# Two mixer and MLP layers, then S5 and forget-gate attention

A Trainium2 kernel in Tile, and a series of changes to it. Each change is traced through the code, then its result is given.

The weights follow `plan` as halves: `load_to` brings them in on `nc.sync` through `raw` tiles, and `pump` either splits a half into F32R `wh` and `wl` tiles or accumulates an ada vector in `ada_block`. Matmul passes such as `g_tok` and `g_feat` take one pair of half tiles at a time, sum into `gbank` PSUM tiles and call `done()`, which steps the generator at the head of each queue once through `tick` and then pumps more weights. Attention, gating, mLSTM and the S5 tables are such generators, so their instructions are emitted between the weight passes. Most activations share one tag in `p_slot`, short-lived ones share `p_mid`, and the framework orders reads, writes and slot reuse from the emitted order.

## The inputs

The reference program's inputs, by name, type and shape:

~~~text
x: float32 [1, 256, 2048]
c: float32 [1, 2048]
w_ada: float32 [2, 2048, 12288]
b_ada: float32 [2, 12288]
g_pre_mix: float32 [2, 2048]
g_post_mix: float32 [2, 2048]
g_pre_mlp: float32 [2, 2048]
g_post_mlp: float32 [2, 2048]
w_in: float32 [2, 2048, 4616]
conv_w: float32 [2, 4, 1024]
conv_b: float32 [2, 1024]
b_i: float32 [2, 4]
b_f: float32 [2, 4]
g_mlstm_head: float32 [2, 4, 256]
g_attn_out: float32 [2, 1024]
attn_sinks: float32 [2, 16]
w_out: float32 [2, 2048, 2048]
w_up: float32 [2, 2048, 8192]
w_down: float32 [2, 8192, 2048]
norm_pre_2: float32 [2, 2048]
norm_post_2: float32 [2, 2048]
s5_w_in_2: float32 [1, 2048, 4096]
s5_a_re_2: float32 [1, 128, 64]
s5_a_im_2: float32 [1, 128, 64]
s5_log_dt_2: float32 [1, 128]
s5_b_re_2: float32 [1, 128, 64, 16]
s5_b_im_2: float32 [1, 128, 64, 16]
s5_c_re_2: float32 [1, 128, 16, 64]
s5_c_im_2: float32 [1, 128, 16, 64]
s5_d_2: float32 [1, 2048]
s5_w_glu_2: float32 [1, 2048, 2048]
s5_b_glu_2: float32 [1, 2048]
s5_w_out_2: float32 [1, 2048, 2048]
kv_norm_2: float32 [2048]
kv_w_2: float32 [2048, 4112]
kv_b_f_2: float32 [16]
fox_w_in_2: float32 [1, 2048, 4096]
fox_w_out_2: float32 [1, 2048, 2048]
~~~

## The kernel

This version passes the check below. Parts that the changes do not touch are left out, as marked.

~~~python
from collections import deque
from contextlib import ExitStack
import concourse.bass as bass
import concourse.tile as tile
from concourse import mybir
from concourse._compat import with_exitstack
F32 = mybir.dt.float32
F32R = mybir.dt.float32r
AF = mybir.ActivationFunctionType
ALU = mybir.AluOpType
AX = mybir.AxisListType
D = 2048
KT = 16
EPS = 1e-6
NEG = -1e30
SLOT = 1028
RAW_BUFS = 5
W_BUFS = 7
N_MID = 9
N_SLOT = 18
STAG = 6
ADA_DELAY = 4
def shaped(v, shape):
    if len(shape) == 3:
        return v.rearrange("p (a b) -> p a b", b=shape[2])
    if len(shape) == 4:
        return v.rearrange("p (a b c) -> p a b c", b=shape[2], c=shape[3])
    if len(shape) == 5:
        return v.rearrange("p (a b c d) -> p a b c d", b=shape[2], c=shape[3], d=shape[4])
    return v
def flat(a):
    return a.rearrange("p a b -> p (a b)")
class Net:
    def __init__(self, ctx, tc, A, plan):
        self.ctx, self.tc, self.nc, self.A = ctx, tc, tc.nc, A
        self.plan = [it + (j,) for it in plan for j in range(2)]
        pool = lambda name, bufs, **k: ctx.enter_context(tc.tile_pool(name=name, bufs=bufs, **k))
        PS = dict(space=bass.MemoryType.PSUM)
        self.p_const = pool("const", 1)
        self.p_raw = pool("raw", RAW_BUFS)
        self.p_w = pool("w", W_BUFS)
        self.p_slot = pool("slot", N_SLOT)
        self.p_mid = pool("mid", N_MID)
        self.p_tab = pool("tab", 3)
# ... lines 45 to 54 left out
        self.dma_at = 0
        self.proc_at = 0
        self.raws = deque()
        self.halves = deque()
        self.made = 0
        self.used = 0
        self.slack = 1
        self.later = []
        self.ada_pend = deque()
        self.ada_state = {}
        self.bg = deque()
        self.side = deque()
        self.lanes = [self.bg, self.side]
        self.on_scale = None
    def y_pool(self, h=False):
        if self.yctx is not None:
            self.yctx.close()
        self.yctx = self.ctx.enter_context(ExitStack())
        self.p_y = self.yctx.enter_context(
            self.tc.tile_pool(name="h" if h else "y", bufs=1 if h else 4, reuse_waits="tile"))
    def const(self, name, shape):
        t = self.p_const.tile(shape, F32, name=name, tag=name)
        self.nc.sync.dma_start(out=t, in_=self.A[name])
        return t
    def const_set(self, name, shape, v):
        t = self.p_const.tile(shape, F32, name=name, tag=name)
        self.nc.gpsimd.memset(t, v)
        return t
    def slot(self, shape, dt=F32, name="s", pool=None):
        n = 1
        for s in shape[1:]:
            n *= s
        assert n <= SLOT, shape
        pool = pool or self.p_slot
        t = pool.tile([128, SLOT], dt, name=name, tag="slot")
        return shaped(t[:, :n], shape)
    def wide(self, name, pool=None):
        ts = [self.slot([128, 1024], name=name, pool=pool) for _ in range(2)]
        return lambda n: ts[n // 2][:, (n % 2) * 512:(n % 2) * 512 + 512]
    def mid(self, w=512, name="mid", shape=None):
        t = self.p_mid.tile([128, 512], F32, name=name, tag="mid")
        return shaped(t[:, :w], shape) if shape else t[:, :w]
    def bank(self, name="pm"):
        return self.ps_m.tile([128, 512], F32, name=name, tag="pm")
    def gbank(self):
        return self.ps_g.tile([128, 512], F32, name="pg", tag="pg")
    def stat(self, w, name):
        return self.p_st.tile([128, w], F32, name=name, tag=name)
    def load_x(self, src=None):
        src = src or self.dx
        self.x = [self.wide("x") for _ in range(2)]
        for t in range(2):
            for h in range(2):
                pair = self.x[t]
                for n in (2 * h, 2 * h + 1):
                    self.nc.sync.dma_start(out=pair(n), in_=src[t][:, n * 512:(n + 1) * 512])
    def store_x(self, t, dst):
        for n in range(4):
            self.nc.gpsimd.dma_start(out=dst[t][:, n * 512:(n + 1) * 512], in_=self.x[t](n))
    def new_dx(self):
        self.dx = [self.p_dram.tile([128, D], F32, name="dx", tag=f"dx{t}") for t in range(2)]
    def pump(self):
        while self.proc_at < len(self.plan):
            it = self.plan[self.proc_at]
            if it[0] == "w" and self.made + 1 > self.used + W_BUFS - self.slack:
                break
            self.load_to(self.proc_at + RAW_BUFS)
            raw = self.raws.popleft()
            if it[0] == "w":
                self.split(raw)
            else:
                self.ada_block(it, raw)
            self.proc_at += 1
        self.load_to(self.proc_at + RAW_BUFS)
    def load_to(self, n):
        while self.dma_at < min(n, len(self.plan)):
            it = self.plan[self.dma_at]
            r = self.p_raw.tile([128, 1024], F32, name="raw", tag="raw")
            j = it[4]
            self.nc.sync.dma_start(out=r, in_=self.A[it[1]][it[2], it[3]][:, j * 1024:(j + 1) * 1024])
            self.raws.append(r)
            self.dma_at += 1
    def split(self, raw):
        nc = self.nc
        wh = self.p_w.tile([128, 1024], F32R, name="wh", tag="wh")
        wl = self.p_w.tile([128, 1024], F32R, name="wl", tag="wl")
# ... lines 141 to 144 left out
    def take(self):
        if not self.halves:
            self.pump()
        return self.halves.popleft()
    def done(self):
        self.tick()
        now, self.later = self.later, []
        for d, fn in now:
            if d <= 0:
                fn()
            else:
                self.later.append((d - 1, fn))
        self.used += 1
        self.pump()
    def tick(self):
        for q in self.lanes:
            while q:
                try:
                    next(q[0])
                    break
                except StopIteration:
                    q.popleft()
    def defer(self, d, fn):
        self.later.append((d, fn))
    def drain(self, q=None):
        q = self.bg if q is None else q
        while q:
            for _ in q.popleft():
                pass
    def ada_setup(self):
# ... lines 175 to 178 left out
        th = self.stat(KT, "cth")
        nc.scalar.activation(out=th, in_=c, func=AF.Tanh, scale=0.5)
        self.cact = self.p_const.tile([128, KT], F32, name="cact", tag="cact")
        nc.vector.scalar_tensor_tensor(out=self.cact, in0=th, scalar=1.0, in1=c, op0=ALU.add, op1=ALU.mult)
        nc.vector.tensor_scalar(out=self.cact, in0=self.cact, scalar1=0.5, scalar2=None, op0=ALU.mult)
    def ada_block(self, it, raw):
        nc = self.nc
        _, name, n, kb, h = it
        if kb == 0 and h == 0:
            while len(self.ada_pend) >= 2:
                self.ada_run()
            self.ada_acc = self.mid(name="acc")
        acc = self.ada_acc
        for j in range(2):
            s = raw[:, j * 512:(j + 1) * 512]
            i = kb * 4 + h * 2 + j
            c = self.cact[:, i:i + 1]
            if i == 0:
                nc.vector.tensor_scalar(out=acc, in0=s, scalar1=c, scalar2=None, op0=ALU.mult)
            else:
                nc.vector.scalar_tensor_tensor(out=acc, in0=s, scalar=c, in1=acc, op0=ALU.mult, op1=ALU.add)
        if kb == 3 and h == 1:
            self.ada_pend.append((int(name[-1]), n // 4, n % 4, acc))
            self.defer(ADA_DELAY, self.ada_run)
    def ada_run(self):
        if self.ada_pend:
            self.ada_finish(*self.ada_pend.popleft())
    def ada_flush(self):
        while self.ada_pend:
            self.ada_run()
    def ada_finish(self, l, vec, j, acc):
        nc = self.nc
        ps = self.bank()
        if vec in (2, 5):
# ... lines 213 to 217 left out
            gb = self.mid(name="gb")
            nc.gpsimd.dma_start(out=gb, in_=self.A["bg_row"][l, vec // 3, j:j + 1].to_broadcast([128, 512]))
            gp = self.mid(name="gp")
            nc.gpsimd.dma_start(out=gp, in_=self.A["gpost_row"][l, vec // 3, j:j + 1].to_broadcast([128, 512]))
            nc.vector.tensor_tensor(out=gb, in0=ps, in1=gb, op=ALU.add)
            nc.vector.tensor_tensor(out=s, in0=gb, in1=gp, op=ALU.mult)
            return
        key = ("col", l, vec // 3)
        if key not in self.ada_state:
            self.ada_state[key] = self.p_cols.tile([128, 2, KT], F32, name="cols", tag="cols")
# ... lines 228 to 242 left out
    def rs(self, ssq, n, k=1):
# ... lines 244 to 246 left out
        r = self.p_st.tile([128, k], F32, name=f"rs_r{k}", tag=f"rs_r{k}", bufs=4)
        nc.gpsimd.tensor_tensor(out=r, in0=t, in1=self.mhalf[:, 0:k], op=ALU.pow)
        return r
    def square(self, a, acc):
        junk = self.mid(name="junk")
        self.nc.scalar.activation(out=junk[:, 0:a.shape[-1]], in_=a, func=AF.Square, accum_out=acc)
    def new_xt(self, n=KT):
        return ([self.slot([128, 4, 256], F32R, name="xh") for _ in range(n // 4)],
                [self.slot([128, 4, 256], F32R, name="xl") for _ in range(n // 4)])
# ... lines 256 to 286 left out
    def quads(self, a):
        return [a[:, m * 128:(m + 1) * 128] for m in range(4)]
# ... lines 289 to 299 left out
    def rows_to_xt(self, src, xt, t, nb, spec={}):
        for b in range(nb):
            v = src(b)
            self.put(xt, b, t, self.flip4(v if isinstance(v, list) else self.quads(v)), spec)
    def op(self, xt, kt):
        return xt[0][kt // 4][:, kt % 4], xt[1][kt // 4][:, kt % 4]
# ... lines 306 to 316 left out
    def g_tok(self, xt, kts, head=None, tail=None):
        ps = [self.gbank() for _ in range(2)]
        kts = list(kts)
        nh = len(kts) // 2
        def half(i, w, t):
            for j in range(2):
                k = 2 * i + j
                s = slice(j * 512, (j + 1) * 512)
                self.mm_tok(ps[t], self.op(xt, kts[k]), w[0][:, s], w[1][:, s], t, k == 0, k == len(kts) - 1)
        a = min(STAG, nh) if head else 0
        b = nh - min(STAG, nh) if tail else nh
        if head:
            ws = [self.take() for _ in range(a)]
            for i in range(a):
                half(i, ws[i], 0)
            head()
            for i in range(a):
                half(i, ws[i], 1)
                self.done()
        for i in range(a, b):
            w = self.take()
            for t in range(2):
                half(i, w, t)
            self.done()
        if tail:
            ws = [self.take() for _ in range(nh - b)]
            for i in range(b, nh):
                half(i, ws[i - b], 0)
            tail(ps[0])
            for i in range(b, nh):
                half(i, ws[i - b], 1)
                self.done()
        return ps
    def g_feat(self, xt, kts):
        ps = [self.gbank() for _ in range(2)]
        kts = list(kts)
        n = len(kts)
        for i in range(0, n, 2):
            wh, wl = self.take()
            for j in range(2):
                x = self.op(xt, kts[i + j])
                for m in range(4):
                    s = slice(j * 512 + m * 128, j * 512 + m * 128 + 128)
                    self.mm_feat(ps[m // 2][:, (m % 2) * 256:(m % 2) * 256 + 256], x, wh[:, s], wl[:, s],
                                 i + j == 0 and m % 2 == 0, i + j == n - 1 and m % 2 == 1)
            self.done()
        return ps
# ... lines 364 to 378 left out
    def g_gate(self, xt):
        ps = self.gbank()
        for i in range(0, KT, 8):
            wh, wl = self.take()
            for j in range(8):
                s = slice(j * 128, (j + 1) * 128)
                self.mm_feat(ps[:, 0:256], self.op(xt, i + j), wh[:, s], wl[:, s], i + j == 0, i + j == KT - 1)
            self.done()
        return ps
# ... lines 388 to 415 left out
        def tail(ps):
            y_of(0, ps)
            self.tile_tail(0, st, spec)
# ... lines 419 to 429 left out
    def out_proj(self, xt, kts, gg, spec):
        nc = self.nc
        st = dict(ys=[self.wide("y", self.p_y) for _ in range(2)], ssq=[self.stat(4, f"ossq{t}") for t in range(2)])
        def y_of(n):
            def f(t, ps):
                self.square(ps, st["ssq"][t][:, n:n + 1])
                nc.vector.tensor_tensor(out=st["ys"][t](n), in0=ps, in1=gg(n), op=ALU.mult)
            return f
        for n in range(3):
            if n == 1:
                self.load_x()
            ps = self.g_tok(xt, kts)
            for t in range(2):
                y_of(n)(t, ps[t])
        return self.finish(st, lambda tail: self.g_tok(xt, kts, tail=tail), spec, y_of(3))
# ... lines 445 to 475 left out
                    def flip(hf=hf, hid=hid):
                        for t in range(2):
                            self.put(hid, 0, t, self.flip4(self.quads(hf[t])), {})
# ... lines 479 to 497 left out
    def start(self):
# ... lines 499 to 506 left out
        for t in range(2):
# ... lines 508 to 512 left out
            self.scaled(t, self.rs(s, D), st)
            self.rows_to_xt(lambda b: st["sc", t][b], None, t, 4, dict(keep=keep))
        xt = self.new_xt()
        key = ("col", 0, 0)
# ... lines 517 to 525 left out
    def mixer_consts(self):
        self.mask = self.const("cmask", [128, 128])
        self.sinks = self.p_const.tile([128, 2, 16], F32, name="sinks", tag="sinks")
        self.nc.sync.dma_start(out=self.sinks, in_=self.A["sinks"].to_broadcast([128, 2, 16]))
        self.gbias = self.const("gbias", [64, 2])
        self.convw = self.const("convw", [128, 2, 8, 5])
        self.gattn = self.const("gattn", [128, 2, 8])
    def attn_gen(self, l, qT, kT, va, ha):
        nc = self.nc
        mx = self.p_st.tile([128, 2, 16], F32, name="mx", tag="mx")
        den = self.p_st.tile([128, 2, 16], F32, name="den", tag="den")
        heads = [(8 * m + 4 * e + a, m, a, 64 * e) for m in range(2) for e in range(2) for a in range(4)]
        st, tabs = {}, {}
        def table(i):
            if i < 16:
                tabs[i] = self.p_tab.tile([128, 256], F32, name="tab", tag="tab")
                nc.gpsimd.dma_start(out=tabs[i], in_=self.A["alibi"][heads[i][0]])
        def scores(i):
            h, m, j, p0 = heads[i]
            table(i + 2)
            tab = tabs.pop(i)
            ps = self.bank("sc")
            q = qT[m][p0:p0 + 64, j]
            nc.tensor.matmul(ps[:, 0:128], lhsT=q[:, 0:128], rhs=kT[p0:p0 + 64, m, 0:128], start=True, stop=True)
            nc.tensor.matmul(ps[:, 128:384], lhsT=q[:, 128:256], rhs=kT[p0:p0 + 64, m, 0:256], start=True, stop=True)
            s = self.mid(384, "s")
            nc.vector.tensor_tensor_reduce(out=s[:, 0:128], in0=ps[:, 0:128], in1=tab[:, 128:256], scale=1.0,
                                           scalar=NEG, op0=ALU.add, op1=ALU.max, accum_out=mx[:, 0, h:h + 1])
            nc.vector.tensor_tensor_reduce(out=s[:, 128:384], in0=ps[:, 128:384], in1=tab, scale=1.0,
                                           scalar=NEG, op0=ALU.add, op1=ALU.max, accum_out=mx[:, 1, h:h + 1])
            nm = self.stat(2, "nm")
            nc.vector.tensor_scalar(out=nm, in0=mx[:, :, h], scalar1=self.sinks[:, l, h:h + 1],
                                    scalar2=-1.0, op0=ALU.max, op1=ALU.mult)
            nc.scalar.activation(out=s[:, 0:128], in_=s[:, 0:128], func=AF.Exp, bias=nm[:, 0:1],
                                 accum_out=den[:, 0, h:h + 1])
            nc.scalar.activation(out=s[:, 128:384], in_=s[:, 128:384], func=AF.Exp, bias=nm[:, 1:2],
                                 accum_out=den[:, 1, h:h + 1])
            es = self.stat(2, "es")
            nc.scalar.activation(out=es, in_=nm, func=AF.Exp, bias=self.sinks[:, l, h:h + 1])
            nc.vector.tensor_tensor(out=den[:, :, h], in0=den[:, :, h], in1=es, op=ALU.add)
            st[i] = s
        def flip(i):
            s = st.pop(i)
            ps = self.bank("pt")
            for b in range(3):
# ... lines 571 to 574 left out
        def pv(i):
            h = heads[i][0]
            pt = st.pop(("p", i))
            if i % 4 == 0:
                st["o"] = self.bank("o")
# ... lines 580 to 606 left out
    def ha_gen(self, l, ha, axt):
        nc = self.nc
        scs = []
        for t in range(2):
            ss = self.stat(2, "hass")
            for i in range(2):
                self.square(ha[t][:, i * 512:(i + 1) * 512], ss[:, i:i + 1])
            s = self.stat(1, "hasum")
            nc.vector.tensor_reduce(out=s, in_=ss, axis=AX.X, op=ALU.add)
            r = self.rs(s, 1024)
            yield
            sc = []
            for i in range(2):
                v = self.mid(name="sc")
                nc.scalar.activation(out=v, in_=ha[t][:, i * 512:(i + 1) * 512], func=AF.Copy, scale=r)
                sc.append(v)
            scs.append(sc)
            if t == 1:
                self.rows_to_xt(lambda b: scs[0][b], axt, 0, 2, dict(gain=self.gattn[:, l]))
            yield
        yield
        self.rows_to_xt(lambda b: scs[1][b], axt, 1, 2, dict(gain=self.gattn[:, l]))
        yield
    def gate_gen(self, l, pg, out):
        nc = self.nc
        gt = [self.slot([128, 4, 256], name="gate") for _ in range(2)]
        R = lambda i, p=0: gt[i // 4][p:p + 32, i % 4]
        f = R(0, 32)
        nc.scalar.activation(out=f, in_=pg[32:64, 0:256], func=AF.Identity, bias=self.gbias[32:64, l:l + 1])
        nc.scalar.activation(out=R(1), in_=pg[0:32, 0:256], func=AF.Identity, bias=self.gbias[0:32, l:l + 1])
        yield
        a = R(2, 32)
        nc.vector.scalar_tensor_tensor(out=a, in0=f, scalar=-1.0, in1=f, op0=ALU.mult, op1=ALU.max)
        nc.scalar.activation(out=a, in_=a, func=AF.Exp, scale=-1.0)
        nc.scalar.activation(out=a, in_=a, func=AF.Ln, bias=1.0)
        yield
        one = self.onesw[0:32, :]
        nc.vector.scalar_tensor_tensor(out=a, in0=f, scalar=0.0, in1=a, op0=ALU.min, op1=ALU.subtract)
        nc.vector.tensor_copy(R(3), a)
        nc.vector.tensor_tensor_scan(out=R(4), data0=one, data1=R(3), initial=0.0, op0=ALU.mult, op1=ALU.add)
        nc.vector.tensor_tensor(out=R(1), in0=R(1), in1=R(4), op=ALU.subtract)
        nc.vector.tensor_tensor_scan(out=R(5), data0=one, data1=R(1), initial=0.0, op0=ALU.mult, op1=ALU.max)
        nc.vector.tensor_tensor(out=R(6), in0=R(4), in1=R(5), op=ALU.add)
        negu = self.p_st.tile([32, 256], F32, name="negu", tag="negu", bufs=1)
        nc.vector.tensor_scalar(out=negu, in0=R(5), scalar1=-1.0, scalar2=None, op0=ALU.mult)
        nc.scalar.activation(out=R(7), in_=R(6), func=AF.Exp, scale=-1.0)
        yield
        yield
        ps = self.bank("gt")
        for t in range(2):
            for i, r in enumerate((1, 7)):
                nc.tensor.transpose(ps[:, (t * 2 + i) * 32:(t * 2 + i) * 32 + 32], R(r)[:, t * 128:(t + 1) * 128],
                                    self.ident[0:32, 0:32])
        cols = self.p_st.tile([128, 2, 2, 32], F32, name="gcol", tag="gcol")
        nc.vector.tensor_copy(cols.rearrange("p a b c -> p (a b c)"), ps[:, 0:128])
        out["cols"] = cols
        out["negu"] = negu
        yield
    def conv_gen(self, l, ps, ft0, qk):
        nc = self.nc
        for b in range(2):
            acc = self.mid(name="cv")
            for e in range(2):
                w = self.convw[:, l, ft0 + b * 2 + e]
                x = ps[b][:, e * 256:e * 256 + 256]
                a = acc[:, e * 256:e * 256 + 256]
                nc.scalar.activation(out=a, in_=x, func=AF.Identity, scale=w[:, 3:4], bias=w[:, 4:5])
                for sh in (1, 2, 3):
                    nc.vector.scalar_tensor_tensor(out=a[:, sh:], in0=x[:, 0:256 - sh], scalar=w[:, 3 - sh:4 - sh],
                                                   in1=a[:, sh:], op0=ALU.mult, op1=ALU.add)
                yield
            th = self.mid(name="th")
            nc.scalar.activation(out=th, in_=acc, func=AF.Tanh, scale=0.5)
            nc.vector.scalar_tensor_tensor(out=flat(qk[:, b * 2:b * 2 + 2]), in0=th, scalar=1.0, in1=acc,
                                           op0=ALU.add, op1=ALU.mult)
    def mlstm_gen(self, qk, vm, gs, num, sc):
        nc = self.nc
        cols, negu = gs["cols"], gs["negu"]
        st = {}
        def stage_a(h):
            psA, psB = self.bank("sA"), self.bank("sB")
            q, k = qk[0][:, h], qk[1][:, h]
            nc.tensor.matmul(psA[:, 0:256], lhsT=k[:, 0:128], rhs=q, start=True, stop=True)
            nc.tensor.matmul(psA[:, 256:384], lhsT=k[:, 128:256], rhs=q[:, 128:256], start=True, stop=True)
            for o, r in ((0, 0), (128, 128), (256, 128)):
                nc.tensor.matmul(psB[:, o:o + 128], lhsT=self.ident[0:32, h:h + 1].to_broadcast([32, 128]),
                                 rhs=negu[:, r:r + 128], start=True, stop=(o == 128))
                if o != 128:
                    nc.tensor.matmul(psB[:, o:o + 128], lhsT=self.ident, rhs=self.mask, start=False, stop=True)
            e = self.mid(384, "e")
            nc.scalar.activation(out=e[:, 0:256], in_=psB[:, 0:256], func=AF.Exp, bias=cols[:, 0, 0, h:h + 1])
            nc.scalar.activation(out=e[:, 256:384], in_=psB[:, 256:384], func=AF.Exp, bias=cols[:, 1, 0, h:h + 1])
            pt = self.mid(384, "mp")
            nc.vector.scalar_tensor_tensor(out=pt, in0=psA[:, 0:384], scalar=0.25 * 128.0 ** -0.5, in1=e,
                                           op0=ALU.mult, op1=ALU.mult)
            st[h] = pt
        def stage_b(h):
            pt = st.pop(h)
            for t in range(2):
                pn = self.bank("pn")
                if t == 0:
                    nc.tensor.matmul(pn[:, 0:257], lhsT=pt[:, 0:128], rhs=vm[0][:, h], start=True, stop=True)
                else:
                    nc.tensor.matmul(pn[:, 0:257], lhsT=pt[:, 128:256], rhs=vm[0][:, h], start=True, stop=False)
                    nc.tensor.matmul(pn[:, 0:257], lhsT=pt[:, 256:384], rhs=vm[1][:, h], start=False, stop=True)
                nc.scalar.activation(out=num[t][:, h], in_=pn[:, 0:257], func=AF.Copy)
                self.square(pn[:, 0:256], sc[:, 0, t, h:h + 1])
        for i in range(6):
            if i >= 2:
                stage_b(i - 2)
            if i < 4:
                stage_a(i)
            if i in (1, 2, 3, 5):
                yield
        a, b = sc[:, 1], sc[:, 2]
        for t in range(2):
            d = num[t][:, :, 256]
            nc.vector.scalar_tensor_tensor(out=a[:, t], in0=d, scalar=-1.0, in1=d, op0=ALU.mult, op1=ALU.max)
        nc.vector.tensor_tensor(out=a, in0=a, in1=cols[:, :, 1, 0:4], op=ALU.max)
        nc.vector.reciprocal(out=b, in_=a)
        nc.vector.tensor_tensor(out=a, in0=sc[:, 0], in1=b, op=ALU.mult)
        nc.vector.tensor_tensor(out=a, in0=a, in1=b, op=ALU.mult)
        r = self.rs(a.rearrange("p a b -> p (a b)"), 256, k=8)
        yield
        nc.vector.tensor_tensor(out=b, in0=b, in1=r.rearrange("p (a b) -> p a b", b=4), op=ALU.mult)
        yield
    def hm_gen(self, l, c, ps, gh, num, sc, hxt):
        nc = self.nc
        th = []
        for t in range(2):
            v = self.mid(name="th")
            nc.scalar.activation(out=v, in_=ps[t], func=AF.Tanh, scale=0.5)
            nc.vector.scalar_tensor_tensor(out=v, in0=v, scalar=1.0, in1=gh, op0=ALU.add, op1=ALU.mult)
            th.append(v)
        yield
        for t in range(2):
            for h in range(2):
                o = th[t][:, h * 256:h * 256 + 256]
                nc.vector.scalar_tensor_tensor(out=o, in0=num[t][:, 2 * c + h, 0:256],
                                               scalar=sc[:, 2, t, 2 * c + h:2 * c + h + 1], in1=o,
                                               op0=ALU.mult, op1=ALU.mult)
        yield
        for t in range(2):
            self.put(hxt, c, t, self.flip4(self.quads(th[t])), {})
        yield
    def mixer(self, l, xt, hook, spec):
        nc = self.nc
        vm = [self.slot([128, 4, 257], name="vm") for _ in range(2)]
        def v_out(c, ps):
            for t in range(2):
                nc.scalar.activation(out=vm[t][:, 2 * c:2 * c + 2, 0:256],
                                     in_=ps[t].rearrange("p (h d) -> p h d", d=256), func=AF.Copy)
        for t in range(2):
            nc.gpsimd.memset(vm[t][:, :, 256:257], 1.0)
        v_out(0, self.g_tok(xt, range(KT), head=hook))
        pf, pt = self.g_mixed(xt)
# ... lines 763 to 765 left out
        nc.vector.tensor_copy(flat(va), pt)
        ha = [self.slot([128, 1024], name="ha", pool=self.p_y) for _ in range(2)]
        qT = {}
        for m in range(2):
            ps = self.g_feat(xt, range(KT))
            qT[m] = self.slot([128, 4, 256], name="qT")
            for b in range(2):
                nc.scalar.activation(out=flat(qT[m][:, b * 2:b * 2 + 2]), in_=ps[b], func=AF.Copy, scale=0.125)
            if m == 0:
                self.bg.append(self.attn_gen(l, qT, kT, va, ha))
        pg = self.g_gate(xt)
        gs = {}
        lane = deque()
        self.lanes.append(lane)
        lane.append(self.gate_gen(l, pg, gs))
        axt = self.new_xt(8)
        self.bg.append(self.ha_gen(l, ha, axt))
        qk = [self.slot([128, 4, 256], name="qk") for _ in range(2)]
        for c in range(2):
            ps = self.g_feat(xt, range(KT))
            lane.append(self.conv_gen(l, ps, c * 4, qk[c]))
        v_out(1, self.g_tok(xt, range(KT)))
        num = [self.slot([128, 4, 257], name="num", pool=self.p_y) for _ in range(2)]
        sc = self.p_st.tile([128, 3, 2, 4], F32, name="msc", tag="msc")
        lane.append(self.mlstm_gen(qk, vm, gs, num, sc))
        hxt = self.new_xt(8)
        for c in range(2):
            gh = self.mid(name="gh")
            nc.gpsimd.dma_start(out=gh, in_=self.A["ghead"][l, c:c + 1].to_broadcast([128, 512]))
            nc.vector.tensor_scalar(out=gh, in0=gh, scalar1=0.5, scalar2=None, op0=ALU.mult)
            ps = self.g_tok(xt, range(KT))
            lane.append(self.hm_gen(l, c, ps, gh, num, sc, hxt))
        self.drain()
        self.drain(lane)
        self.lanes.pop()
        self.ada_flush()
        oxt = (hxt[0] + axt[0], hxt[1] + axt[1])
        return self.out_proj(oxt, list(range(8, 16)) + list(range(8)), self.ada_state[("gg", l, 2)], spec)
    def sincos(self, th, sn, cs, w):
        nc = self.nc
        TT, TS, ST = nc.vector.tensor_tensor, nc.vector.tensor_scalar, nc.vector.scalar_tensor_tensor
        t = [self.mid(w, "sct") for _ in range(3)]
        k, y2, p = t
        big = 12582912.0
        TS(out=k, in0=th, scalar1=0.15915494309189535, scalar2=big, op0=ALU.mult, op1=ALU.add)
        TS(out=k, in0=k, scalar1=big, scalar2=None, op0=ALU.subtract)
        for c in (6.28125, 0.0019353071693331003, 1.0253131677018246e-11):
# ... lines 813 to 836 left out
    def s5_consts(self):
# ... lines 838 to 842 left out
        dr = lambda name, shape: self.p_dram.tile(shape, F32, name=name, tag=name)
# ... lines 844 to 847 left out
        self.a8 = self.p_const.tile([128, 4, 64], F32, name="a8", tag="a8")
    def s5_tables(self):
        nc = self.nc
        TT, TS, ST = nc.vector.tensor_tensor, nc.vector.tensor_scalar, nc.vector.scalar_tensor_tensor
        par = self.slot([128, 4, 128], name="par")
        nc.gpsimd.dma_start(out=par[:, 0:3], in_=self.A["s5par"])
        ar, ai, dt, base = (par[:, i] for i in range(4))
        nc.gpsimd.memset(base, 2.718281828459045)
# ... lines 856 to 865 left out
        co = self.p_st.tile([128, 2, 128], F32, name="coef", tag="coef", bufs=1)
        A = self.p_st.tile([128, 2, 128], F32, name="abar", tag="abar", bufs=1)
# ... lines 868 to 884 left out
        E = self.slot([128, 8, 2, 64], name="E")
        P = self.slot([128, 2, 64, 8], name="P")
# ... lines 887 to 946 left out
        for qq in range(18):
# ... lines 948 to 960 left out
            if pend and (qq >= 16 or len(pend) >= 2):
                a = pend.popleft()
                if a[0] % 2 == 0:
                    zr = self.slot([128, 4, 240], name="zr")
                    nc.gpsimd.memset(zr[:, :, 128:240], 0.0)
                zstage(a[0], kstage(*a), zr)
            yield
            if qq < 16:
                TT(out=k4(ct[:, 1]), in0=c4[1], in1=p4[0], op=ALU.mult)
                TT(out=t4, in0=c4[0], in1=p4[1], op=ALU.mult)
                ST(out=flat(ct[:, 1]), in0=flat(ct[:, 1]), scalar=-1.0, in1=tm, op0=ALU.mult, op1=ALU.subtract)
                nc.gpsimd.dma_start(out=self.d_c[qq], in_=ct.rearrange("p r g m -> p (r g m)"))
                bb = self.p_st.tile([128, 2, 80], F32, name="bb", tag="bb", bufs=4)
                nc.gpsimd.memset(bb[:, :, 64:80], 0.0)
                cn = self.p_st.tile([128, 2, 64], F32, name="cn", tag="cn", bufs=4)
                nc.vector.tensor_copy(cn[:, 0], cb[:, 0, 0])
# ... lines 977 to 989 left out
        def fetch2(b):
            if b < 16:
                et = self.slot([128, 8, 2, 64], name="et")
                bt = self.slot([128, 8, 2, 64], name="bt")
                for j in range(8):
                    nc.gpsimd.dma_start(out=et[j * 16:j * 16 + 16].rearrange("p g r s -> p (g r s)"),
                                        in_=self.d_e[j:j + 1, b * 1024:b * 1024 + 1024].to_broadcast([16, 1024]))
                nc.gpsimd.dma_start(out=bt.rearrange("p g r s -> p (g r s)"), in_=self.A["s5b1"][b])
                ebs[b] = (et, bt)
        fetch2(0)
        yield
        for b in range(16):
            et, bt = ebs.pop(b)
            t = [self.mid(512, "tb", [128, 8, 64]) for _ in range(2)]
            E_ = [et[:, :, r] for r in range(2)]
            B_ = [bt[:, :, r] for r in range(2)]
            o = self.slot([128, 8, 2, 64], name="ob")
            TT(out=o[:, :, 0], in0=B_[0], in1=E_[0], op=ALU.mult)
            TT(out=t[0], in0=B_[1], in1=E_[1], op=ALU.mult)
            TT(out=o[:, :, 0], in0=o[:, :, 0], in1=t[0], op=ALU.subtract)
            yield
            TT(out=o[:, :, 1], in0=B_[0], in1=E_[1], op=ALU.mult)
            TT(out=t[1], in0=B_[1], in1=E_[0], op=ALU.mult)
            TT(out=o[:, :, 1], in0=o[:, :, 1], in1=t[1], op=ALU.add)
            nc.gpsimd.dma_start(out=self.d_b[b], in_=o.rearrange("p g r s -> p (g r s)"))
            fetch2(b + 1)
            for _ in range(4):
                yield
    def s5_in(self, c, us, H, Y):
        nc = self.nc
        ug = self.slot([128, 8, 128], name="ug")
        for t in range(2):
            for qa in range(4):
                nc.gpsimd.dma_start(out=ug[qa * 32 + t * 16:qa * 32 + t * 16 + 16],
                                    in_=us[t][:, qa * 128:qa * 128 + 128])
        tabs = {}
        def fetch(kind, i):
            b = self.slot([128, 8, 128], name="tz" if kind else "bp")
            if kind == 0:
                nc.sync.dma_start(out=b.rearrange("p a b -> p (a b)"), in_=self.d_b[c * 4 + i])
            else:
                g0 = (c * 8 + i * 2) * 4
                for j in range(8):
                    src = self.d_z[g0 * 16:g0 * 16 + 128].rearrange("(g c) m -> c g m", c=16)[:, :, 16 * j:16 * j + 128]
                    nc.sync.dma_start(out=b[j * 16:j * 16 + 16], in_=src)
            tabs[kind, i] = b
        yield
        fetch(0, 0)
# ... lines 1038 to 1041 left out
        U = self.slot([128, 8, 128], name="U")
# ... lines 1043 to 1048 left out
        def product(ps, kind, h):
            for i in range(4):
                w = tabs[kind, h * 2 + i // 2]
                for qa in range(4):
                    nc.tensor.matmul(ps[qa * 32:qa * 32 + 32, i * 128:i * 128 + 128],
# ... lines 1054 to 1079 left out
    def s5_scan(self, H):
        nc = self.nc
        TT = nc.vector.tensor_tensor
# ... lines 1083 to 1096 left out
    def s5_out(self, H, Y, yT):
        nc = self.nc
        TT, TS, ST = nc.vector.tensor_tensor, nc.vector.tensor_scalar, nc.vector.scalar_tensor_tensor
# ... lines 1100 to 1151 left out
    def s5(self, xt, hook, spec):
        nc = self.nc
        self.y_pool(h=True)
        H = self.p_y.tile([128, 33, 2, 64], F32, name="H", tag="H")
# ... lines 1156 to 1211 left out
    def fox_gate(self, pg, out):
# ... lines 1213 to 1223 left out
        d = self.p_dram.tile([16, 256], F32, name="ncum", tag="ncum")
# ... lines 1225 to 1231 left out
        cc = self.p_st.tile([128, 2, 32], F32, name="ccol", tag="ccol")
# ... lines 1233 to 1235 left out
    def fox_attn(self, qT, kT, v, o, gs):
        nc = self.nc
        st, nb, pos = {}, {}, {}
        rd = self.p_st.tile([128, 2, 16], F32, name="frd", tag="frd")
# ... lines 1240 to 1245 left out
        def scores(h):
            g, e = h // 4, h % 4
            if h % 2 == 0:
                rows(h // 2 + 1)
            ps = self.bank("fs")
            q, k = qT[g][:, e], kT[g][:, e]
            nc.tensor.matmul(ps[:, 0:128], lhsT=q[:, 0:128], rhs=k[:, 0:128], start=True, stop=True)
            nc.tensor.matmul(ps[:, 128:384], lhsT=q[:, 128:256], rhs=k[:, 0:256], start=True, stop=True)
            b = self.mid(384, "fb")
            c = nb[h // 2][:, (h % 2) * 256:(h % 2) * 256 + 256]
            if h % 2:
                nb.pop(h // 2)
            nc.vector.tensor_tensor(out=b[:, 0:128], in0=c[:, 0:128], in1=self.mask3[:, 0], op=ALU.add)
            nc.vector.tensor_tensor(out=b[:, 128:384], in0=c, in1=flat(self.mask3[:, 1:3]), op=ALU.add)
            mx = self.stat(2, "fmx")
            nc.vector.tensor_tensor_reduce(out=b[:, 0:128], in0=ps[:, 0:128], in1=b[:, 0:128], scale=1.0, scalar=NEG,
                                           op0=ALU.add, op1=ALU.max, accum_out=mx[:, 0:1])
            nc.vector.tensor_tensor_reduce(out=b[:, 128:384], in0=ps[:, 128:384], in1=b[:, 128:384], scale=1.0,
                                           scalar=NEG, op0=ALU.add, op1=ALU.max, accum_out=mx[:, 1:2])
            cc = gs["ccol"][:, :, h]
            nc.vector.tensor_tensor(out=mx, in0=mx, in1=cc, op=ALU.add)
            nc.vector.tensor_tensor(out=mx, in0=cc, in1=mx, op=ALU.subtract)
            den = self.stat(2, "fden")
            nc.scalar.activation(out=b[:, 0:128], in_=b[:, 0:128], func=AF.Exp, bias=mx[:, 0:1], accum_out=den[:, 0:1])
            nc.scalar.activation(out=b[:, 128:384], in_=b[:, 128:384], func=AF.Exp, bias=mx[:, 1:2],
                                 accum_out=den[:, 1:2])
            nc.vector.tensor_scalar(out=den, in0=den, scalar1=2.0, scalar2=None, op0=ALU.mult)
            nc.vector.reciprocal(out=rd[:, :, h], in_=den)
            st[h] = b
# ... lines 1275 to 1310 left out
    def fox(self, xt, hook, keep):
# ... lines 1312 to 1358 left out
        for c in range(4):
            ps = self.g_tok(xq, range(KT))
            self.bg.append(z_gen(c, ps))
        self.drain()
        gg = self.row_gain("npost", 1)
        self.out_proj(oxt, range(KT), gg, None)
def chunk(name, n, kbs):
    return [("w", name, n, kb) for kb in kbs]
def spread(ws, ads):
    out, ads, acc = [], list(ads), 0.0
    r = len(ads) / len(ws)
    for w in ws:
        acc += r
        while acc >= 1 and ads:
            out.append(ads.pop(0))
            acc -= 1
        out.append(w)
    return out + ads
def ada_items(l, vecs):
    return [("a", f"w_ada{l}", v * 4 + j, kb) for v in vecs for j in range(4) for kb in range(4)]
def mixer_items(l):
    it = []
    for n in range(9):
        if n == 4:
            it += [("w", f"w_gate{l}", 0, 0)]
        it += chunk(f"w_in{l}", n, range(4))
    for n in range(4):
        it += chunk(f"w_out{l}", n, (2, 3, 0, 1))
    return it
def mlp_items(l):
    it = []
    for g in range(8):
        for c in range(2):
            it += chunk(f"w_up{l}", 2 * g + c, range(4))
        for n in range(4):
            it += chunk(f"w_down{l}", n, (2 * g, 2 * g + 1))
    return it
def plan():
    p = [("a", "w_ada0", v * 4 + j, kb) for j in range(4) for v in range(2) for kb in range(4)]
    m = mixer_items(0)
    p += spread(m[:-4], ada_items(0, (2, 3, 4))) + m[-4:]
    m = mlp_items(0)
    p += spread(m[:-12], ada_items(1, (0, 1)) + ada_items(0, (5,)) + ada_items(1, (3, 4))) + m[-12:]
    m = mixer_items(1)
    p += spread(m[:-4], ada_items(1, (2,))) + m[-4:]
    m = mlp_items(1)
    p += m[:88] + spread(m[88:116], ada_items(1, (5,))) + m[116:]
    for n in range(8):
        p += chunk("w_s5in", n, range(4))
    for n in range(4):
        p += chunk("w_glu", n, range(4))
    for n in range(4):
        p += chunk("w_s5out", n, range(4))
    for n in range(4, 8):
        p += chunk("w_kv", n, range(4))
    p += [("w", "w_kvgate", 0, 0)]
    for n in range(4):
        p += chunk("w_kv", n, range(4))
    for n in range(8):
# ... lines 1418 to 1422 left out
def tile_net(ctx, tc, A, out):
# ... lines 1424 to 1428 left out
    for l in range(2):
        xt, hook = net.mixer(l, xt, hook, lambda: net.cols(l, 1))
        if l == 1:
            net.side.append(net.s5_tables())
        xt, hook = net.mlp(l, xt, hook, (lambda: net.cols(1, 0)) if l == 0 else (lambda: dict(gain=net.gs5)))
        net.drain(net.side)
    keep = []
    def fox_spec():
        keep.extend(net.slot([128, 4, 256], name="xn") for _ in range(4))
        return dict(gain=net.gfox[:, 0], keep=keep)
    xt, hook = net.s5(xt, hook, fox_spec)
    net.fox(xt, hook, keep)
def _blocks(np, w):
    k, n = w.shape
    return np.ascontiguousarray(
        w.reshape(k // 512, 4, 128, n // 512, 512).transpose(3, 0, 2, 1, 4)).reshape(n // 512, k // 512, 128, 2048)
def _cols(np, v):
    a = v.reshape(v.shape[:-1] + (v.shape[-1] // 128, 128))
    return np.ascontiguousarray(np.moveaxis(a, -1, 0))
def layout(np, i):
    f = lambda n: np.asarray(i[n])
    A = {}
# ... lines 1451 to 1466 left out
    A["gbias"] = np.ascontiguousarray(np.concatenate([np.tile(f("b_i"), (1, 8)), np.tile(f("b_f"), (1, 8))], 1).T)
# ... lines 1468 to 1471 left out
    for l in range(2):
# ... lines 1473 to 1476 left out
        gt = np.concatenate([np.tile(w[:, 3072:3076], (1, 8)), np.tile(w[:, 3076:3080], (1, 24))], 1)
# ... lines 1478 to 1482 left out
    A["kvbf"] = np.tile(f("kv_b_f_2"), 2).reshape(32, 1)
# ... lines 1484 to 1487 left out
    A["w_kvgate"] = np.ascontiguousarray(np.tile(w[:, 4096:], (1, 8)).reshape(16, 128, 128).transpose(1, 0, 2)).reshape(1, 1, 128, 2048)
# ... lines 1489 to 1492 left out
    A["i16"] = np.ascontiguousarray(np.tile(np.eye(32, dtype=np.float32)[:, :16], (4, 1)))
# ... lines 1494 to 1502 left out
    B = np.stack([f("s5_b_re_2")[0], f("s5_b_im_2")[0]])
# ... lines 1504 to 1506 left out
    A["s5b1"] = np.ascontiguousarray(np.tile(b1.transpose(1, 0, 2), (1, 8, 1)))
    C = np.stack([f("s5_c_re_2")[0], f("s5_c_im_2")[0]])
# ... lines 1509 to 1514 left out
def kernel(**inputs):
# ... lines 1516 to 1520 left out
    A = {n[3:]: nc.dram_tensor(n, a.shape, mybir.dt.from_np(a.dtype), kind="ExternalInput").ap()
         for n, a in arrays.items()}
    out = nc.dram_tensor("out_0_dram", (2, 128, D), F32, kind="ExternalOutput").ap()
# ... lines 1524 to 1528 left out
~~~

## The check

Each version is built for the chip and then run in the instruction-level simulator with its race detector on. The run must end, and the outputs must be finite and agree with the reference within bounds. A version can fail by a data race (a PSUM bank conflict among them), a semaphore race, a deadlock, NaN or inf, wrong values, a read of memory that it has not written, or a refusal by the build. The simulator fills memory that was never written with NaN and refuses most reads of bytes that still belong to an earlier tile. Tile gives a tile its slot at its first write; tiles of one tag take their slots in the order in which the code first writes them, while other ready work may be reordered; a deadlock over slots is found when the kernel is built.

## Change 1, to the kernel above

This one passes the check and is taken as given; some later changes start from it.

~~~diff
--- before.py
+++ after.py
@@ -1013,7 +1013,7 @@
             TT(out=o[:, :, 1], in0=o[:, :, 1], in1=t[1], op=ALU.add)
             nc.gpsimd.dma_start(out=self.d_b[b], in_=o.rearrange("p g r s -> p (g r s)"))
             fetch2(b + 1)
-            for _ in range(4):
+            for _ in range(5):
                 yield
     def s5_in(self, c, us, H, Y):
         nc = self.nc
@@ -1402,7 +1402,7 @@
     m = mixer_items(1)
     p += spread(m[:-4], ada_items(1, (2,))) + m[-4:]
     m = mlp_items(1)
-    p += m[:88] + spread(m[88:116], ada_items(1, (5,))) + m[116:]
+    p += spread(m[:64], ada_items(1, (5,))) + m[64:]
     for n in range(8):
         p += chunk("w_s5in", n, range(4))
     for n in range(4):
~~~

## Change 2, on top of change 1

~~~diff
--- before.py
+++ after.py
@@ -13,11 +13,11 @@
 KT = 16
 EPS = 1e-6
 NEG = -1e30
-SLOT = 1028
-RAW_BUFS = 5
+SLOT = 1040
+RAW_BUFS = 3
 W_BUFS = 7
 N_MID = 9
-N_SLOT = 18
+N_SLOT = 17
 STAG = 6
 ADA_DELAY = 4
 def shaped(v, shape):
@@ -64,7 +64,6 @@
         self.ada_state = {}
         self.bg = deque()
         self.side = deque()
-        self.lanes = [self.bg, self.side]
         self.on_scale = None
     def y_pool(self, h=False):
         if self.yctx is not None:
@@ -157,7 +156,7 @@
         self.used += 1
         self.pump()
     def tick(self):
-        for q in self.lanes:
+        for q in (self.bg, self.side):
             while q:
                 try:
                     next(q[0])
@@ -539,7 +538,7 @@
         def table(i):
             if i < 16:
                 tabs[i] = self.p_tab.tile([128, 256], F32, name="tab", tag="tab")
-                nc.gpsimd.dma_start(out=tabs[i], in_=self.A["alibi"][heads[i][0]])
+                nc.sync.dma_start(out=tabs[i], in_=self.A["alibi"][heads[i][0]])
         def scores(i):
             h, m, j, p0 = heads[i]
             table(i + 2)
@@ -662,7 +661,7 @@
         out["cols"] = cols
         out["negu"] = negu
         yield
-    def conv_gen(self, l, ps, ft0, qk):
+    def conv(self, l, ps, ft0, qk):
         nc = self.nc
         for b in range(2):
             acc = self.mid(name="cv")
@@ -670,11 +669,10 @@
                 w = self.convw[:, l, ft0 + b * 2 + e]
                 x = ps[b][:, e * 256:e * 256 + 256]
                 a = acc[:, e * 256:e * 256 + 256]
-                nc.scalar.activation(out=a, in_=x, func=AF.Identity, scale=w[:, 3:4], bias=w[:, 4:5])
+                nc.vector.tensor_scalar(out=a, in0=x, scalar1=w[:, 3:4], scalar2=w[:, 4:5], op0=ALU.mult, op1=ALU.add)
                 for sh in (1, 2, 3):
                     nc.vector.scalar_tensor_tensor(out=a[:, sh:], in0=x[:, 0:256 - sh], scalar=w[:, 3 - sh:4 - sh],
                                                    in1=a[:, sh:], op0=ALU.mult, op1=ALU.add)
-                yield
             th = self.mid(name="th")
             nc.scalar.activation(out=th, in_=acc, func=AF.Tanh, scale=0.5)
             nc.vector.scalar_tensor_tensor(out=flat(qk[:, b * 2:b * 2 + 2]), in0=th, scalar=1.0, in1=acc,
@@ -775,29 +773,25 @@
                 self.bg.append(self.attn_gen(l, qT, kT, va, ha))
         pg = self.g_gate(xt)
         gs = {}
-        lane = deque()
-        self.lanes.append(lane)
-        lane.append(self.gate_gen(l, pg, gs))
+        self.bg.appendleft(self.gate_gen(l, pg, gs))
         axt = self.new_xt(8)
         self.bg.append(self.ha_gen(l, ha, axt))
         qk = [self.slot([128, 4, 256], name="qk") for _ in range(2)]
         for c in range(2):
             ps = self.g_feat(xt, range(KT))
-            lane.append(self.conv_gen(l, ps, c * 4, qk[c]))
+            self.conv(l, ps, c * 4, qk[c])
         v_out(1, self.g_tok(xt, range(KT)))
         num = [self.slot([128, 4, 257], name="num", pool=self.p_y) for _ in range(2)]
         sc = self.p_st.tile([128, 3, 2, 4], F32, name="msc", tag="msc")
-        lane.append(self.mlstm_gen(qk, vm, gs, num, sc))
+        self.bg.append(self.mlstm_gen(qk, vm, gs, num, sc))
         hxt = self.new_xt(8)
         for c in range(2):
             gh = self.mid(name="gh")
             nc.gpsimd.dma_start(out=gh, in_=self.A["ghead"][l, c:c + 1].to_broadcast([128, 512]))
             nc.vector.tensor_scalar(out=gh, in0=gh, scalar1=0.5, scalar2=None, op0=ALU.mult)
             ps = self.g_tok(xt, range(KT))
-            lane.append(self.hm_gen(l, c, ps, gh, num, sc, hxt))
+            self.bg.append(self.hm_gen(l, c, ps, gh, num, sc, hxt))
         self.drain()
-        self.drain(lane)
-        self.lanes.pop()
         self.ada_flush()
         oxt = (hxt[0] + axt[0], hxt[1] + axt[1])
         return self.out_proj(oxt, list(range(8, 16)) + list(range(8)), self.ada_state[("gg", l, 2)], spec)
@@ -1013,8 +1007,7 @@
             TT(out=o[:, :, 1], in0=o[:, :, 1], in1=t[1], op=ALU.add)
             nc.gpsimd.dma_start(out=self.d_b[b], in_=o.rearrange("p g r s -> p (g r s)"))
             fetch2(b + 1)
-            for _ in range(5):
-                yield
+            yield
     def s5_in(self, c, us, H, Y):
         nc = self.nc
         ug = self.slot([128, 8, 128], name="ug")
~~~

The change enlarges `SLOT`, lowers `RAW_BUFS` and `N_SLOT`, folds the mixer's lane into `bg` with an inline `conv`, moves the `alibi` loads to `nc.sync`, and leaves one yield ending each `s5_tables` block. Two things are to be checked: whether 17 `p_slot` slots cover every set of tiles live together, and whether `gate_gen` fills `gs` before `mlstm_gen` reads it.

`xt` is four `xh` and four `xl` tiles, read until the closing loop's last `g_tok`. Two `vm` and two `qk` tiles are read by `mlstm_gen`. The gain, called as `gg(n)` in `out_proj` the way a `wide` is, takes two. `axt`, from `new_xt(8)`, is four tiles read in `out_proj`. That makes 8 + 2 + 2 + 2 + 4 = 18, against `N_SLOT = 17`.

`ha_gen` stands before `mlstm_gen` on `bg`, so `axt` is written while `vm` and `qk` await their readers. `bg` gets 49 steps between the queueing of `attn_gen` and the last read of `xt`, for `gate_gen`'s five, the 16 heads and `ha_gen`'s four up to its first `put`. The last `xl` finds 17 slots held. `gg` and `axt` wait for `out_proj`, which reads that `xl`; `qk` and `vm` wait for `mlstm_gen`; `xt` waits for passes that need more weights. The three `raw` slots hold halves consumed by code emitted after the blocked write, so the next `raw` load waits too.

`gate_gen`, put in front by `appendleft`, fills `gs` in five steps, before `mlstm_gen` is queued. The slots alone close the circle.

Verdict: it deadlocks.

Result: the version deadlocked.

~~~text
DeadlockException: Deadlock detected!
Tile raw_2990 (needed by I-2991, InstDMACopy from kernel.py::133) is waiting for a slot of tag 'raw' (without tag= or offset=, a tile's tag is its name) of pool 'raw' (bufs=3); all of that tag's slots are held by raw_2933, raw_2938, raw_2942.
Tile xl_2052 (needed by I-2979, InstTensorScalarPtr from kernel.py::265) is waiting for a slot of tag 'slot' of pool 'slot' (bufs=17); all of that tag's slots are held by gg_805, gg_806, qk_2053, qk_2054, vm_697, vm_698, xh_2049, xh_2050, xh_249, xh_250, xh_251, xh_252, xl_2051, xl_253, xl_254, xl_255, xl_256.
If the tiles on a line above must be live at the same time, raise bufs= for their tag or give some of them another tag.
  line 1517, in kernel: with tile.TileContext(nc) as tc:
~~~

## Change 3, on top of change 1

~~~diff
--- before.py
+++ after.py
@@ -64,7 +64,6 @@
         self.ada_state = {}
         self.bg = deque()
         self.side = deque()
-        self.lanes = [self.bg, self.side]
         self.on_scale = None
     def y_pool(self, h=False):
         if self.yctx is not None:
@@ -157,7 +156,7 @@
         self.used += 1
         self.pump()
     def tick(self):
-        for q in self.lanes:
+        for q in (self.bg, self.side):
             while q:
                 try:
                     next(q[0])
@@ -539,7 +538,7 @@
         def table(i):
             if i < 16:
                 tabs[i] = self.p_tab.tile([128, 256], F32, name="tab", tag="tab")
-                nc.gpsimd.dma_start(out=tabs[i], in_=self.A["alibi"][heads[i][0]])
+                nc.sync.dma_start(out=tabs[i], in_=self.A["alibi"][heads[i][0]])
         def scores(i):
             h, m, j, p0 = heads[i]
             table(i + 2)
@@ -662,7 +661,7 @@
         out["cols"] = cols
         out["negu"] = negu
         yield
-    def conv_gen(self, l, ps, ft0, qk):
+    def conv(self, l, ps, ft0, qk):
         nc = self.nc
         for b in range(2):
             acc = self.mid(name="cv")
@@ -670,11 +669,10 @@
                 w = self.convw[:, l, ft0 + b * 2 + e]
                 x = ps[b][:, e * 256:e * 256 + 256]
                 a = acc[:, e * 256:e * 256 + 256]
-                nc.scalar.activation(out=a, in_=x, func=AF.Identity, scale=w[:, 3:4], bias=w[:, 4:5])
+                nc.vector.tensor_scalar(out=a, in0=x, scalar1=w[:, 3:4], scalar2=w[:, 4:5], op0=ALU.mult, op1=ALU.add)
                 for sh in (1, 2, 3):
                     nc.vector.scalar_tensor_tensor(out=a[:, sh:], in0=x[:, 0:256 - sh], scalar=w[:, 3 - sh:4 - sh],
                                                    in1=a[:, sh:], op0=ALU.mult, op1=ALU.add)
-                yield
             th = self.mid(name="th")
             nc.scalar.activation(out=th, in_=acc, func=AF.Tanh, scale=0.5)
             nc.vector.scalar_tensor_tensor(out=flat(qk[:, b * 2:b * 2 + 2]), in0=th, scalar=1.0, in1=acc,
@@ -775,29 +773,25 @@
                 self.bg.append(self.attn_gen(l, qT, kT, va, ha))
         pg = self.g_gate(xt)
         gs = {}
-        lane = deque()
-        self.lanes.append(lane)
-        lane.append(self.gate_gen(l, pg, gs))
+        self.bg.appendleft(self.gate_gen(l, pg, gs))
         axt = self.new_xt(8)
         self.bg.append(self.ha_gen(l, ha, axt))
         qk = [self.slot([128, 4, 256], name="qk") for _ in range(2)]
         for c in range(2):
             ps = self.g_feat(xt, range(KT))
-            lane.append(self.conv_gen(l, ps, c * 4, qk[c]))
+            self.conv(l, ps, c * 4, qk[c])
         v_out(1, self.g_tok(xt, range(KT)))
         num = [self.slot([128, 4, 257], name="num", pool=self.p_y) for _ in range(2)]
         sc = self.p_st.tile([128, 3, 2, 4], F32, name="msc", tag="msc")
-        lane.append(self.mlstm_gen(qk, vm, gs, num, sc))
+        self.bg.append(self.mlstm_gen(qk, vm, gs, num, sc))
         hxt = self.new_xt(8)
         for c in range(2):
             gh = self.mid(name="gh")
             nc.gpsimd.dma_start(out=gh, in_=self.A["ghead"][l, c:c + 1].to_broadcast([128, 512]))
             nc.vector.tensor_scalar(out=gh, in0=gh, scalar1=0.5, scalar2=None, op0=ALU.mult)
             ps = self.g_tok(xt, range(KT))
-            lane.append(self.hm_gen(l, c, ps, gh, num, sc, hxt))
+            self.bg.append(self.hm_gen(l, c, ps, gh, num, sc, hxt))
         self.drain()
-        self.drain(lane)
-        self.lanes.pop()
         self.ada_flush()
         oxt = (hxt[0] + axt[0], hxt[1] + axt[1])
         return self.out_proj(oxt, list(range(8, 16)) + list(range(8)), self.ada_state[("gg", l, 2)], spec)
~~~

The change removes the mixer's separate lane, queues its generators on `bg`, runs `conv` inline with its first step on VectorE, and issues the `alibi` loads from `nc.sync`. Two things are to be checked: whether `gs`, `qk`, `num` and `sc` are each written before their readers in the new order, and whether the `gbank` tiles that `hm_gen` reads can be held until it runs.

`bg` runs `gate_gen`, put in front by `appendleft`, then `attn_gen`, `ha_gen`, `mlstm_gen` and the two `hm_gen`, and `tick` steps only its head. `gs` is therefore filled before anything behind it gets another step. Without its `yield`, `conv` is a plain function: each call writes all of `qk[c]` before returning, and both calls precede the append of `mlstm_gen`. `hm_gen` gets no step until `mlstm_gen` is exhausted, so `num` and `sc` are written first. The VectorE step computes the same `x * w[:, 3:4] + w[:, 4:5]`.

The `g_gate` bank is read in `gate_gen`'s first step, beside the two banks of the next `g_feat`: three. `conv` and `v_out` read their two banks at once. In the closing loop c = 0's two can be unread while c = 1 fills two more: four, with no further `gbank()` before `self.drain()` reaches `hm_gen`. The version it starts from also fills four, since c = 0's `conv_gen` first steps after c = 1 has begun both its banks. `mlstm_gen`, which must come first, takes its PSUM from `bank()`, so `hm_gen` can be reached with all four held.

Verdict: it passes the check.

Result: the version passed the check.

## Change 4, on top of change 3

~~~diff
--- before.py
+++ after.py
@@ -1007,7 +1007,7 @@
             TT(out=o[:, :, 1], in0=o[:, :, 1], in1=t[1], op=ALU.add)
             nc.gpsimd.dma_start(out=self.d_b[b], in_=o.rearrange("p g r s -> p (g r s)"))
             fetch2(b + 1)
-            for _ in range(5):
+            for _ in range(4):
                 yield
     def s5_in(self, c, us, H, Y):
         nc = self.nc
@@ -1396,7 +1396,7 @@
     m = mixer_items(1)
     p += spread(m[:-4], ada_items(1, (2,))) + m[-4:]
     m = mlp_items(1)
-    p += spread(m[:64], ada_items(1, (5,))) + m[64:]
+    p += m[:88] + spread(m[88:116], ada_items(1, (5,))) + m[116:]
     for n in range(8):
         p += chunk("w_s5in", n, range(4))
     for n in range(4):
~~~

The change returns the last loop of `s5_tables` to four trailing yields and spreads layer 1's vec 5 `ada_items` over `m[88:116]` instead of `m[:64]`. Two things are to be checked: whether `ada_finish` writes the vec 5 gain before the MLP reads it, and whether that gain's slots and the `et`, `bt` and `ob` tiles get `p_slot` slots without a circular wait.

`mlp_items(1)` holds 8 × 16 = 128 items, and `spread` lays the 16 vec 5 items among the 28 of `m[88:116]`. All 32 ada halves precede the last 12 weight items, which are 24 halves. The last `ada_block` defers `ada_run` with `ADA_DELAY = 4`, so it fires on the fifth `done()` afterwards, with those final passes still to come. The plan line, `pump`, `ada_block` and `mlp` now have exactly the text of the kernel printed at the top, which passes, so the gain's write and its read are emitted in that kernel's order.

For the slots, what remains different from the printed kernel is the mixer and `tick`. Both mixers end with `bg` drained, and `side` receives `s5_tables` only after the layer 1 mixer returns. There `tick` steps `bg` and `side`, the same two queues that `self.lanes` holds once `self.lanes.pop()` has removed `lane`. `used` advances in `done()` and `proc_at` in `pump`, and neither looks at the lanes. From the MLP on, `et`, `bt`, `ob` and the gain are thus first written in the printed kernel's order, with its 18 slots, and that order fits.

Verdict: it passes the check.

Result: the version passed the check.

## Change 5, to the kernel above

~~~diff
--- before.py
+++ after.py
@@ -157,7 +157,7 @@
         self.used += 1
         self.pump()
     def tick(self):
-        for q in self.lanes:
+        for q in (self.bg, self.side):
             while q:
                 try:
                     next(q[0])
~~~

The change makes `tick` step only `bg` and `side`, while `mixer` still appends its generators to `lane` and drains that queue near its end. Two things are to be checked: whether the `gbank` tiles read by `gate_gen`, `conv_gen` and `hm_gen` are released before later matmul groups need their slots, and whether `qk` and `gs` are written before `mlstm_gen` reads them.

The generators on `lane` are now emitted only by `self.drain(lane)`, after the closing loop's last `g_tok`. The `gbank` tiles unread until then are one from `g_gate`, two for each `conv_gen` and two for each `hm_gen`: nine. Each is a whole bank, and the Trainium skill's PSUM page gives eight in all, which `ps_g` shares with `ps_m`. From `g_gate` on, the kernel above has at most four such tiles unread at once. Here the gate bank, c = 0's two and c = 1's two already make five, so in a `ps_g` sized for those four the second bank of c = 1's `g_feat`, wanted in its first take at m = 2, waits.

TensorE stops at that matmul, so taken halves are not released. The 7 `wh` slots fill, the next `split` waits, and behind it the 5 `raw` slots fill and the next `nc.sync` load waits. `v_out(1, ...)` reads a later `g_tok` on `nc.scalar`, and `gate_gen`'s reads of `pg` are emitted on `nc.scalar` after it. The reads that would free a bank thus stand behind work that needs one.

`drain(lane)` does keep queue order, `gate_gen`, both `conv_gen`, then `mlstm_gen`, so `gs` and `qk` would precede their reader. The banks close the circle first.

Verdict: it deadlocks.

Result: the version deadlocked.

~~~text
DeadlockException: Deadlock detected!
Tile pg_2512 (needed by I-2519, InstMatmult from kernel.py::314) is waiting for a slot of tag 'pg' (without tag= or offset=, a tile's tag is its name) of pool 'ps_g' (bufs=4); all of that tag's slots are held by pg_1935, pg_2059, pg_2060, pg_2511.
Tile wh_2577 (needed by I-2579, InstActivation from kernel.py::141) is waiting for a slot of tag 'wh' (without tag= or offset=, a tile's tag is its name) of pool 'w' (bufs=7); all of that tag's slots are held by wh_2231, wh_2285, wh_2354, wh_2410, wh_2458, wh_2497, wh_2540.
Tile raw_2581 (needed by I-2582, InstDMACopy from kernel.py::134) is waiting for a slot of tag 'raw' (without tag= or offset=, a tile's tag is its name) of pool 'raw' (bufs=5); all of that tag's slots are held by raw_2462, raw_2501, raw_2505, raw_2509, raw_2544.
[cut]
~~~

## Change 6, on top of change 3

~~~diff
--- before.py
+++ after.py
@@ -669,7 +669,7 @@
                 w = self.convw[:, l, ft0 + b * 2 + e]
                 x = ps[b][:, e * 256:e * 256 + 256]
                 a = acc[:, e * 256:e * 256 + 256]
-                nc.vector.tensor_scalar(out=a, in0=x, scalar1=w[:, 3:4], scalar2=w[:, 4:5], op0=ALU.mult, op1=ALU.add)
+                nc.scalar.activation(out=a, in_=x, func=AF.Identity, scale=w[:, 3:4], bias=w[:, 4:5])
                 for sh in (1, 2, 3):
                     nc.vector.scalar_tensor_tensor(out=a[:, sh:], in0=x[:, 0:256 - sh], scalar=w[:, 3 - sh:4 - sh],
                                                    in1=a[:, sh:], op0=ALU.mult, op1=ALU.add)
~~~

The change moves the first step of the inline `conv`, the scaled and biased read of `ps`, from VectorE's `tensor_scalar` to ScalarE's `activation` with `AF.Identity`. Two things are to be checked: whether the VectorE taps on `a` and `ps` are ordered after that `activation`, and whether ScalarE's queue reaches it without waiting on work that needs the same `gbank` slots released.

The `activation` writes all 256 columns of `a`, and each of the three `scalar_tensor_tensor` taps reads `a[:, sh:]` as `in1`. That is a read after a write across engines, which the framework orders with a semaphore, so no tap starts before `a` is complete. Both engines also read `ps[b]`, and the Trainium skill's PSUM page says that ScalarE and VectorE collide on one bank and quadrant even for two reads. The taps of one `e` follow their own `activation` through `a`, and the framework serializes two engines' accesses to one bank of one tile, which orders the next `activation` on that tile after them. Identity of `scale * in + bias` is the same `x * w[:, 3:4] + w[:, 4:5]`.

`conv` is called inline right after its `g_feat`, so these reads are emitted before the next `gbank()` of c = 1's `g_feat` or of `v_out(1, ...)`. The gate bank is read in `gate_gen`'s first step, at the first `done()` of c = 0's `g_feat`. When `conv` runs, only its own two banks await readers. Everything ahead of it on ScalarE was emitted earlier and depends on no later matmul, so nothing in front of it waits for the banks that it frees.

Verdict: it passes the check.

Result: the version passed the check.
